# A change to a kernel

A Trainium2 kernel in raw Bass. Each change is traced through the code before it is run; then its result is given, and at the end why.

## The inputs

From the reference program:

~~~python
D_MODEL = 2048
BATCH = 1
SEQ = 256
DEPTH = 2
N_A_LAYERS = max(DEPTH // 2, 1)
N_B_LAYERS = DEPTH - N_A_LAYERS
SSM_EXPAND = 2
D_INNER = SSM_EXPAND * D_MODEL
SSM_HEAD_DIM = 64
SSM_HEADS = D_INNER // SSM_HEAD_DIM
SSM_GROUPS = 8
D_STATE = 128
D_CONV = 4
CHUNK = 128
GN = SSM_GROUPS * D_STATE
CONV_DIM = D_INNER + 2 * GN
D_IN_PROJ = D_INNER + CONV_DIM + SSM_HEADS
ATT_HEAD_DIM = 64
ATT_HEADS = D_MODEL // ATT_HEAD_DIM
KV_HEADS = 4
Q_PER_KV = ATT_HEADS // KV_HEADS
Q_WIDTH = ATT_HEADS * ATT_HEAD_DIM
KV_WIDTH = KV_HEADS * ATT_HEAD_DIM
WINDOW = 128
ROT_DIM = ATT_HEAD_DIM // 4
ROPE_THETA = 500000.0
ALPHA = (2.0 * DEPTH) ** 0.25
BETA = (8.0 * DEPTH) ** -0.25
EPS = 1e-5
DEPTH_2 = 1
N_MIXERS = 2
GRID_W = 64
NA_HEADS = 16
NA_HEAD_DIM = D_MODEL // NA_HEADS
WIN_H = 8
WIN_W = 16
ML_PROJ_FACTOR = 2
ML_INNER = ML_PROJ_FACTOR * D_MODEL
ML_HEADS = 4
ML_HEAD_DIM = ML_INNER // ML_HEADS
ML_QKV_BLOCK = 4
ML_CONV_K = 4
ML_CHUNK = 64
MLP_HIDDEN = 4 * D_MODEL
def setup_inputs(seed=0):
    out = dict(first_inputs(seed))
    for name, value in second_inputs(seed + 1).items():
        if name != "x":
            out[name + "_2"] = value
    return out
def setup_inputs(seed=0):
    import zlib
    import numpy as np
    out = dict(_drawn_inputs(seed))
    spreads = {}
    factors = {'a_conv_b': 5.252,
     'a_norm_w': 7.383,
     'kv_b': 8.0,
     'b_q_bias': 8.0,
     'b_sinks': 8.0,
     'norm_mix_2': 7.775,
     'norm_mlp_2': 9.415,
     'na_q_gain_2': 8.0,
     'na_k_gain_2': 8.0,
     'na_rel_bias_2': 2.903}
    for name, (base, spread) in spreads.items():
        noise = np.random.default_rng([zlib.crc32(name.encode()), seed]).standard_normal(out[name].shape)
        drawn = base * np.exp(spread * noise) if base else spread * noise
        out[name] = __import__('jax').numpy.asarray(drawn.astype(out[name].dtype))
    for name, factor in factors.items():
        out[name] = (out[name] * factor).astype(out[name].dtype)
    return out
~~~

## The kernel

This version passes the check below. Parts that the changes do not touch are left out, as marked.

~~~python
from contextlib import ExitStack
import numpy as np
import concourse.bass as bass
from concourse import mybir
P = 128
D = 2048
T = 256
NT = T // P
KT = D // P
ND = D // 512
D_INNER = 4096
NH_S = 64
NG = 8
HG = NH_S // NG
CONV_DIM = 6144
DT_COL = D_INNER + CONV_DIM
X_COL = D_INNER
B_COL = 2 * D_INNER
C_COL = 2 * D_INNER + NG * P
KVH = 4
QPK = 8
NAH = 16
GRID_W = 64
WIN_H = 8
WIN_W = 16
HID = 8192
QT = 4
ALPHA = float(np.float32(4.0 ** 0.25))
EPS = 1e-5
RMS_EPS = 1e-6
NEG = -1e30
NA_SCALE = float(np.float32(P ** -0.5))
QUANT = 12288.0
ALU = mybir.AluOpType
ACT = mybir.ActivationFunctionType
AX_X = mybir.AxisListType.X
# ... lines 37 to 40 left out
C_NORMW = 96
C_CONV = C_NORMW + 32
C_DTB = C_CONV + 48 * 5
C_ALOG = C_DTB + 1
C_QG = C_ALOG + 1
C_KG = C_QG + 1
C_SINK = C_KG + 1
C_DSK = C_SINK + 32
NCOL = C_DSK + NH_S
K_ID, K_TRI, K_ATT, K_FREQ = 0, 128, 512, 896
NCON = 904
def plan():
    u = []
    def b(tag, w, col):
        return [("B", tag + (i,), w, 4 * i, col) for i in range(4)]
    def out_proj(g):
        return [("B", ("ao", g, nb), "a_w_out", 4 * g, nb * 512) for nb in range(ND)]
# ... lines 58 to 87 left out
def pieces12(x, n):
    out = []
    for _ in range(n):
        step = 2.0 ** (np.floor(np.log2(abs(x))) - 11)
        p = float(np.round(x / step) * step)
        out.append(p)
        x -= p
    return out
class Lines:
    def __init__(self, nc, ctx):
        self.nc, self.ctx = nc, ctx
        self.q = {e: [] for e in ("sync", "act", "dve", "pe", "pool")}
        self.n = {}
    def sem(self, name):
        s = self.ctx.enter_context(self.nc.semaphore(name))
        self.n[name] = 0
        return (name, s)
    def put(self, eng, fn, after, sem=None, by=1):
        waits = {}
        for w in after:
            for name, s, v in (w if isinstance(w, list) else [w]):
                if v > waits.get(name, (s, 0))[1]:
                    waits[name] = (s, v)
        self.q[eng].append((fn, waits, sem, by))
        if sem is None:
            return []
        self.n[sem[0]] += by
        return [(sem[0], sem[1], self.n[sem[0]])]
    def run(self, eng, e):
        seen = {}
        for fn, waits, sem, by in self.q[eng]:
            for name, (s, v) in waits.items():
                if seen.get(name, 0) < v:
                    e.wait_ge(s, v)
                    seen[name] = v
            r = fn(e)
            if sem is not None:
                r.then_inc(sem[1], by)
def stack_kernel(nc, wst, xT, xtok, pos, cols, rows, nabias, consts, out, dbg=None, upto=None):
# ... lines 127 to 129 left out
    NU = len(units)
    scratch = nc.dram_tensor("cum_scratch", [NH_S, T], F32, kind="Internal").ap()
    with ExitStack() as ctx:
        L = Lines(nc, ctx)
        def sb(name, shape, dt=F32):
            return ctx.enter_context(nc.sbuf_tensor(name, shape, dt))
        s_raw = [L.sem(f"s_raw{i}") for i in range(3)]
        s_hi, s_lo, s_mm = L.sem("s_hi"), L.sem("s_lo"), L.sem("s_mm")
        s_act, s_dve, s_pe, s_pool = L.sem("s_act"), L.sem("s_dve"), L.sem("s_pe"), L.sem("s_pool")
# ... lines 139 to 142 left out
        A1h = sb("A1h", [P, KT, T], F32R)
        A1l = sb("A1l", [P, KT, T], F32R)
        A2h = sb("A2h", [P, KT, T], F32R)
        A2l = sb("A2l", [P, KT, T], F32R)
        XR = sb("XR", [P, NT, D])
        CO = sb("CO", [P, NCOL])
        KO = sb("KO", [P, NCON])
        SM = sb("SM", [P, 512])
        W = sb("W", [P, 11904])
        bank = [ctx.enter_context(nc.psum_tensor(f"bank{i}", [P, 512], F32)) for i in range(8)]
        def A(fn, *after):
            return L.put("act", fn, after, s_act)
        def V(fn, *after):
            return L.put("dve", fn, after, s_dve)
        def G(fn, *after):
            return L.put("pool", fn, after, s_pool)
        def M(fn, *after, sig=False):
            return L.put("pe", fn, after, s_pe if sig else None)
        def load_dma(dst, src, sem, *after):
            return L.put("sync", lambda e: e.dma_start(dst, src), after, sem, 16)
        def dma(dst, src, name, *after):
            return load_dma(dst, src, L.sem(name), *after)
        def act(out_, in_, func, *after, **kw):
            return A(lambda e: e.activation(out_, in_, func, **kw), *after)
        def tt(out_, a, b, op, *after):
            return V(lambda e: e.tensor_tensor(out_, a, b, op), *after)
        def ts(out_, a, s1, s2, op0, op1, *after):
            if s2 is None:
                return V(lambda e: e.tensor_scalar(out_, a, s1, None, op0), *after)
            return V(lambda e: e.tensor_scalar(out_, a, s1, s2, op0, op1), *after)
        def stt(out_, a, s, b, op0, op1, *after):
            return V(lambda e: e.scalar_tensor_tensor(out=out_, in0=a, scalar=s, in1=b, op0=op0, op1=op1), *after)
        def ttr(out_, a, b, scale, init, op0, op1, acc, *after):
            return V(lambda e: e.tensor_tensor_reduce(out=out_, in0=a, in1=b, scale=scale, scalar=init,
                                                      op0=op0, op1=op1, accum_out=acc), *after)
        def vcopy(out_, in_, *after):
            return V(lambda e: e.tensor_copy(out_, in_), *after)
        def transpose(out_, in_, *after, sig=False, n=P):
            return M(lambda e: e.transpose(out_, in_, KO[0:n, K_ID:K_ID + n]), *after, sig=sig)
        def mm(out_, lhsT, rhs, start, stop, *after, sig=False):
            return M(lambda e: e.matmul(out_, lhsT, rhs, start=start, stop=stop), *after, sig=sig)
        def rsqrt(dst, src, n, *after):
            return G(lambda e: e.tensor_tensor(dst, src, SM[:, S_MH:S_MH + n], ALU.pow), *after)
        S_MH = 0
        S_COS = 8
        S_SIN = 40
        S_BN = 72
        S_MV = 120
        S_RS = 124
        S_NB = 126
        S_R2 = 128
        S_SS = 130
        S_A = 132
        S_G2N, S_B2N = 160, 176
        S_T = 192
        N_SUM2 = 248 + 4
        main_free = [[], [], [], []]
        side = [bank[4 + i] for i in range(4)]
        side_free = [[] for _ in range(4)]
        nxt_bank = [0]
        nxt_side = [0]
        def side_bank():
            nxt_side[0] += 1
            return nxt_side[0] % 4
        def main_bank():
            b = nxt_bank[0] % 4
            nxt_bank[0] += 1
            return b
        k = V(lambda e: e.memset(W[:, 4096:4096 + 384], 0.0))
        for _ in range(5):
            mm(side[3][:, 0:T], W[:, 4096:4096 + P], W[:, 4096 + P:4096 + P + T], True, True, k)
        raw_tok, hi_tok, lo_tok, mm_tok, w_tok = {}, {}, {}, {}, {}
        def load(u):
            if u < NU:
                raw_tok[u] = load_dma(raw[:, u % 3, :], wst[u], s_raw[u % 3],
                                      *([hi_tok[u - 3], lo_tok[u - 3]] if u >= 3 else []))
        def hi(u):
            if u < NU and u not in hi_tok:
                s = u % 3
                hi_tok[u] = L.put("act", lambda e: e.activation(whi[:, s, :], raw[:, s, :], ACT.Copy),
                                  [raw_tok[u], mm_tok[u - 3]], s_hi)
        def lo(u):
            if u < NU and u not in lo_tok:
                s = u % 3
                lo_tok[u] = L.put("dve", lambda e: e.tensor_tensor(wlo[:, s, :], raw[:, s, :], whi[:, s, :],
                                                                   ALU.subtract),
                                  [raw_tok[u], hi_tok[u], mm_tok[u - 3]], s_lo)
                w_tok[u] = [hi_tok[u] + lo_tok[u]] * 4
        t_mh = V(lambda e: e.memset(SM[:, S_MH:S_MH + 8], -0.5))
        a1_tok = [[[], []] for _ in range(KT)]
        a2_tok = [[[], []] for _ in range(KT)]
        s_x0 = [L.sem(f"s_x0_{k}") for k in range(4)]
        s_w = [[L.sem(f"s_w{u}_{k}") for k in range(4)] for u in range(4)]
        xs_tok, w_piece = [], {}
        def load_piece(u, k):
            w_piece[u, k] = load_dma(raw[:, u % 3, k * 512:(k + 1) * 512], wst[u][:, k * 512:(k + 1) * 512], s_w[u][k],
                                     *([hi_tok[u - 3], lo_tok[u - 3]] if u >= 3 else []))
        def split_piece(u, k, high=True, low=True):
            w_in, wh, wl = (b[:, u % 3, k * 512:(k + 1) * 512] for b in (raw, whi, wlo))
            if high:
                hi_tok[u] = L.put("act", lambda e: e.activation(wh, w_in, ACT.Copy), [w_piece[u, k], mm_tok[u - 3]],
                                  s_hi)
            if low:
                lo_tok[u] = L.put("dve", lambda e: e.tensor_tensor(wl, w_in, wh, ALU.subtract),
                                  [w_piece[u, k], hi_tok[u], mm_tok[u - 3]], s_lo)
                w_tok.setdefault(u, []).append(hi_tok[u] + lo_tok[u])
        def load_x(c):
            xc_tok[c] = dma(W[:, c * 1024:(c + 1) * 1024], xT[:, c * 1024:(c + 1) * 1024], f"s_ld_x{c}")
        def stage_x(c):
            xs = W[:, c * 1024:(c + 1) * 1024]
            h = A1h[:, 4 * c:4 * c + 4, :].rearrange("p k t -> p (k t)")
            low = A1l[:, 4 * c:4 * c + 4, :].rearrange("p k t -> p (k t)")
            th = act(h, xs, ACT.Copy, xc_tok[c])
            tl = tt(low, xs, h, ALU.subtract, xc_tok[c], th)
            for k in range(4 * c, 4 * c + 4):
                a1_tok[k] = [th + tl] * 2
            x_staged.extend(th + tl)
        mm_tok[-1] = mm_tok[-2] = mm_tok[-3] = []
        xc_tok, x_staged = {}, []
        for k in range(4):
            xs_tok.append(load_dma(W[:, k * T:(k + 1) * T], xT[:, k * T:(k + 1) * T], s_x0[k]))
            load_piece(0, k)
        for c in (1, 2):
# ... lines 266 to 269 left out
        for k in range(4):
            x_in = W[:, k * T:(k + 1) * T]
            th = act(A1h[:, k, :], x_in, ACT.Copy, xs_tok[k])
            split_piece(0, k, low=False)
            tl = tt(A1l[:, k, :], x_in, A1h[:, k, :], ALU.subtract, xs_tok[k], th)
            split_piece(0, k, high=False)
            a1_tok[k] = [th + tl] * 2
        for k in range(4):
            load_piece(3, k)
# ... lines 279 to 289 left out
        def load_residual():
            for t in range(NT):
                tk = dma(XR[:, t, :], xtok[:, t, :], f"s_ld_xr{t}")
                for nb in range(ND):
                    xr_tok[t][nb] = tk
        def signalled(fn, after=()):
            return L.put("pe", fn, after, s_mm)
        def a_unit(u, b, ah, al, toks):
            s = u % 3
            o = bank[b][:, 0:T]
            for k in range(KT):
                wh, wl = whi[:, s, k * P:(k + 1) * P], wlo[:, s, k * P:(k + 1) * P]
                w = [w_tok[u][k // 4]] + toks[k] + ([main_free[b]] if k == 0 else [])
                mm(o, wh, ah[:, k, :], k == 0, False, *w)
                mm(o, wh, al[:, k, :], False, False)
                if k < KT - 1:
                    mm(o, wl, ah[:, k, :], False, False)
                else:
                    mm_tok[u] = signalled(lambda e: e.matmul(o, wl, ah[:, k, :], start=False, stop=True))
            return [mm_tok[u]]
        def b_half(u, t, b, ah, al, kt0, toks, first, last, ks=range(4)):
            s = u % 3
            o = bank[b][:, :]
            for k in ks:
                h, low = ah[:, kt0 + k, t * P:(t + 1) * P], al[:, kt0 + k, t * P:(t + 1) * P]
                wh, wl = whi[:, s, k * 512:(k + 1) * 512], wlo[:, s, k * 512:(k + 1) * 512]
                w = [w_tok[u][k], toks[kt0 + k][t]]
                if k == 0 and first:
                    w.append(main_free[b])
                mm(o, h, wh, first and k == 0, False, *w)
                mm(o, low, wh, False, False)
                if k < 3:
                    mm(o, h, wl, False, False)
                else:
                    done = signalled(lambda e, o=o, h=h, wl=wl: e.matmul(o, h, wl, start=False, stop=last))
                    if t == 1:
                        mm_tok[u] = done
                    return done
        def add_to_residual(nb, t, b, done, scale=1.0, factor=None):
            x = XR[:, t, nb * 512:(nb + 1) * 512]
            if factor is not None:
                k = stt(x, bank[b][:, :], factor[:, t:t + 1], x, ALU.mult, ALU.add, done, xr_tok[t][nb], r3_tok[0])
            elif scale == 1.0:
                k = tt(x, bank[b][:, :], x, ALU.add, done, xr_tok[t][nb])
            else:
                k = stt(x, x, scale, bank[b][:, :], ALU.mult, ALU.add, done, xr_tok[t][nb])
            main_free[b] = k
            xr_tok[t][nb] = k
        bn_tok = [[None] * ND for _ in range(NT)]
        def bn_piece(nb, t):
            bn_tok[t][nb] = V(lambda e: e.bn_stats(out=SM[:, S_BN + t * 24 + nb * 6:S_BN + t * 24 + nb * 6 + 6],
                                                   in_=XR[:, t, nb * 512:(nb + 1) * 512]), xr_tok[t][nb])
        ss_tok = [[None] * ND for _ in range(NT)]
        def square_piece(nb, t, junk, *after):
            ss_tok[t][nb] = act(junk, XR[:, t, nb * 512:(nb + 1) * 512], ACT.Square, xr_tok[t][nb], *after,
                                accum_out=SM[:, S_A + 4 * t + nb:S_A + 4 * t + nb + 1])
        def rms_rstd(t, dst, eps):
            k = V(lambda e: e.tensor_reduce(SM[:, S_SS + t:S_SS + t + 1], SM[:, S_A + 4 * t:S_A + 4 * t + 4],
                                            axis=AX_X, op=ALU.add), *ss_tok[t])
            k = ts(SM[:, S_SS + t:S_SS + t + 1], SM[:, S_SS + t:S_SS + t + 1], 1.0 / D, eps, ALU.mult, ALU.add, k)
            return rsqrt(SM[:, dst + t:dst + t + 1], SM[:, S_SS + t:S_SS + t + 1], 1, k, t_mh)
        tr_tok = [None] * ND
        class Turner:
            def __init__(self, norm, src, g, b, wtmp, *after):
                self.norm_piece, self.src, self.g, self.b, self.after = norm, src, g, b, after
                self.tmp = [W[:, wtmp + i * 512:wtmp + (i + 1) * 512] for i in range(2)]
                self.free = [[], []]
                self.n_tok = {}
            def norm(self, n):
                if n < 2 * ND:
                    self.n_tok[n] = self.norm_piece(n // 2, n % 2)
            def turn(self, n):
                c, t = n // 2, n % 2
                tmp = self.tmp[t]
                self.e = []
                for pr in range(2):
                    b = (2 * n + pr) % 4
                    for i in range(2):
                        f = (2 * pr + i) * P
                        pt = transpose(side[b][:, i * P:(i + 1) * P], self.src(t, c)[:, f:f + P], self.n_tok[n],
                                       side_free[b], t_ko, sig=True)
                    for i in range(2):
                        k = 4 * c + 2 * pr + i
                        o, x = tmp[:, (2 * pr + i) * P:(2 * pr + i + 1) * P], side[b][:, i * P:(i + 1) * P]
                        e = self.affine(o, x, k, pr == 1, pt, self.free[t])
                    side_free[b] = e
                    self.e += e
                tr_tok[c] = pt
            def affine(self, o, x, k, on_act, *after):
                g, b = self.g[:, k:k + 1], self.b[:, k:k + 1] if self.b is not None else None
                if on_act:
                    return act(o, x, ACT.Identity, *after, *self.after, scale=g, bias=0.0 if b is None else b)
                if b is None:
                    return ts(o, x, g, None, ALU.mult, ALU.bypass, *after, *self.after)
                return ts(o, x, g, b, ALU.mult, ALU.add, *after, *self.after)
            def halve(self, n):
                c, t = n // 2, n % 2
                tmp = self.tmp[t].rearrange("p (k c) -> p k c", k=4)
                h, low = A1h[:, 4 * c:4 * c + 4, t * P:(t + 1) * P], A1l[:, 4 * c:4 * c + 4, t * P:(t + 1) * P]
                th = act(h, tmp, ACT.Copy, self.e)
                tl = tt(low, tmp, h, ALU.subtract, th, self.e)
                self.free[t] = tl
                for k in range(4 * c, 4 * c + 4):
                    a1_tok[k][t] = th + tl
            def norms(self, c):
                for t in range(NT):
                    self.norm(2 * c + t)
            def quarter(self, c):
                if c >= ND:
                    return
                for pr in range(2):
                    n = 2 * c + pr
                    bk = side[n % 4]
                    for i in range(2):
                        for t in range(NT):
                            pt = transpose(bk[:, i * T + t * P:i * T + (t + 1) * P],
                                           self.src(t, c)[:, (2 * pr + i) * P:(2 * pr + i + 1) * P],
                                           self.n_tok[2 * c + t], side_free[n % 4], sig=True)
                    for i in range(2):
                        k = 4 * c + 2 * pr + i
                        e = self.affine(self.tmp[pr][:, i * T:(i + 1) * T], bk[:, i * T:(i + 1) * T], k,
                                        pr == 1 or c == 1, pt, self.free[pr])
                    side_free[n % 4] = e
                    k = 4 * c + 2 * pr
                    tmp = self.tmp[pr].rearrange("p (k c) -> p k c", k=2)
                    th = act(A1h[:, k:k + 2, :], tmp, ACT.Copy, e)
                    tl = tt(A1l[:, k:k + 2, :], tmp, A1h[:, k:k + 2, :], ALU.subtract, th, e)
                    self.free[pr] = tl
                    a1_tok[k] = a1_tok[k + 1] = [th + tl] * 2
                tr_tok[c] = pt
        def ln_stats(t):
            k = V(lambda e: e.bn_aggr(out=SM[:, S_MV + 2 * t:S_MV + 2 * t + 2],
                                      in_=SM[:, S_BN + 24 * t:S_BN + 24 * t + 24]), *bn_tok[t])
            k = ts(SM[:, S_RS + t:S_RS + t + 1], SM[:, S_MV + 2 * t + 1:S_MV + 2 * t + 2], EPS, None,
                   ALU.add, ALU.bypass, k)
            stat_tok[t] = rsqrt(SM[:, S_RS + t:S_RS + t + 1], SM[:, S_RS + t:S_RS + t + 1], 1, k, t_mh)
        def ln_chunk(c, t):
            x = XR[:, t, c * 512:(c + 1) * 512]
            if t == 1 or c == 0:
                k = ts(x, x, SM[:, S_MV + 2 * t:S_MV + 2 * t + 1], SM[:, S_RS + t:S_RS + t + 1],
                       ALU.subtract, ALU.mult, stat_tok[t], xr_tok[t][c])
            else:
                if c == 1:
                    mean_tok[0] = stt(SM[:, S_NB + t:S_NB + t + 1], SM[:, S_MV + 2 * t:S_MV + 2 * t + 1], -1.0,
                                      SM[:, S_RS + t:S_RS + t + 1], ALU.mult, ALU.mult, stat_tok[t])
                k = act(x, x, ACT.Identity, stat_tok[t], mean_tok[0], xr_tok[t][c],
                        scale=SM[:, S_RS + t:S_RS + t + 1], bias=SM[:, S_NB + t:S_NB + t + 1])
            xr_tok[t][c] = k
            return k
        stat_tok = [None, None]
        mean_tok = [None]
        def layernorm(g, b, wtmp, *after):
            return Turner(ln_chunk, lambda t, c: XR[:, t, c * 512:(c + 1) * 512], g, b, wtmp, *after)
        def affine_residual(layer, wrow, wjunk, *after):
            srow = [L.sem(f"s_row{layer}_{i}") for i in range(2)]
            junk_free = []
            ld = {}
            def rowload(c, *free):
                i = c % 2
                for n in range(2):
                    r = 2 * layer + n
                    ld[c] = load_dma(W[:, wrow + i * 1024 + n * 512:wrow + i * 1024 + (n + 1) * 512],
                                     rows[r:r + 1, c * 512:(c + 1) * 512].partition_broadcast(P), srow[i], *free)
            rowload(0, *after)
            rowload(1, *after)
            yield
            for c in range(ND):
                i = c % 2
                g_r = W[:, wrow + i * 1024:wrow + i * 1024 + 512]
                b_r = W[:, wrow + i * 1024 + 512:wrow + i * 1024 + 1024]
                last = []
                for t in range(NT):
                    x = XR[:, t, c * 512:(c + 1) * 512]
                    m = tt(x, x, g_r, ALU.mult, ld[c], xr_tok[t][c], tr_tok[c])
                    m = tt(x, b_r, x, ALU.add, m)
                    xr_tok[t][c] = m
# ... lines 466 to 477 left out
        W_CUM, W_E = 0, 2048
        W_XDT, W_XD, W_ZS, W_Y = 5120, 6144, 7168, 8192
        W_CBM, W_XF = 9216, 9600
        W_DTS = 11136
# ... lines 482 to 493 left out
            def late(banks, done):
                ps = bank[banks[0]]
                k = act(xf[slot], ps[:, 0:T], ACT.Identity, done[0], xf_free[slot], t_co, x_staged,
                        scale=CO[:, c0 + 3:c0 + 4], bias=CO[:, c0 + 4:c0 + 5])
                for j in (1, 2, 3):
                    k = stt(xf[slot][:, j:], ps[:, 0:T - j], CO[:, c0 + 3 - j:c0 + 4 - j], xf[slot][:, j:],
                            ALU.mult, ALU.add, k, done[0])
                main_free[banks[0]] = k
                def post():
                    xf_tok[slot] = act(xf[slot], xf[slot], ACT.Silu, k)
                return post
            return late
        def dt_stage(banks, done):
# ... lines 507 to 533 left out
            k1 = ts(dh, dl, QUANT, None, ALU.add, ALU.bypass, k)
            k1 = ts(dh, dh, QUANT, None, ALU.subtract, ALU.bypass, k1)
            k = tt(dl, dl, dh, ALU.subtract, k, k1)
            k1 = V(lambda e: e.tensor_tensor_scan(ch, dh, dh, 0.0, ALU.add, ALU.bypass), k1)
            k2 = V(lambda e: e.tensor_tensor_scan(cl, dl, dl, 0.0, ALU.add, ALU.bypass), k)
            cum_dram.append(dma(scratch, ch, "s_cumst", k1))
            yield
            k3 = act(u, cl, ACT.Exp, k2, scale=-1.0)
# ... lines 542 to 544 left out
            yield
            for i, (src, kk) in enumerate(((dt, k3), (a, k4), (ch, k1))):
                for t in range(NT):
                    o = side[1][:, (2 * i + t) * n:(2 * i + t + 1) * n]
                    pt = transpose(o, src[:, t * P:(t + 1) * P], kk, t_ko, side_free[1], sig=True, n=n)
            yield
            k = vcopy(W[:, W_DTS:W_DTS + 384], side[1][:, 0:384], pt)
            side_free[1] = k
            dts_tok.append(k)
        def per_head(ap):
            return ap.unsqueeze(2).broadcast_to([P, HG, 64])
        def cum_load(g):
            if g < NG:
                cum_tok[g] = dma(W[:, W_CUM:W_CUM + 2048],
                                 scratch.rearrange("h t -> (h t)").unsqueeze(0)[:, g * 2048:(g + 1) * 2048]
                                 .partition_broadcast(P), f"s_cum{g}", cum_dram[0], cum_free[0], x_staged)
        cum_tok = {}
        cum_free = [[]]
        def ssd(g):
            cum = W[:, W_CUM:W_CUM + 2048]
            E = W[:, W_E:W_E + 3072]
# ... lines 566 to 569 left out
            def differences(heads):
                for h in heads:
                    c = W_DTS + 256 + g * HG + h
                    act(E[:, h * 384:h * 384 + T], cum[:, h * T:(h + 1) * T], ACT.Relu,
                        cum_tok[g], dts_tok[0], m_free[0], scale=-1.0, bias=W[:, c:c + 1])
                    dif[h] = act(E[:, h * 384 + T:(h + 1) * 384], cum[:, h * T + P:(h + 1) * T], ACT.Relu,
                                 scale=-1.0, bias=W[:, c + 64:c + 65])
                    cum_free[0] = dif[h]
            def decays(hh):
                e4 = E[:, hh * 1536:(hh + 1) * 1536]
                return act(e4, e4, ACT.Exp, dif[4 * hh + 3], scale=-1.0)
            def masked(hh, e):
                m = E[:, hh * 1536:(hh + 1) * 1536].rearrange("p (h c) -> p h c", h=4)
                return tt(m, m, mask_t.unsqueeze(1).broadcast_to([P, 4, 384]), ALU.mult, e, kcb)
            def heads_out(hh, m):
                for h in range(4 * hh, 4 * hh + 4):
                    xdt = [W[:, W_XDT + t * 512 + h * 64:W_XDT + t * 512 + (h + 1) * 64] for t in range(NT)]
                    mh = E[:, h * 384:(h + 1) * 384]
                    mm(side[0][:, h * 64:(h + 1) * 64], mh[:, 0:P], xdt[0], True, True,
                       m, xd_tok[0], xd_tok[1], side_free[0], side_free[1])
                    mm(side[1][:, h * 64:(h + 1) * 64], mh[:, P:T], xdt[0], True, False)
                    k = mm(side[1][:, h * 64:(h + 1) * 64], mh[:, T:384], xdt[1], False, True, sig=True)
                return k
            def by_head(ap):
                return ap.rearrange("p (h c) -> p h c", h=HG)
            y = [W[:, W_Y + t * 512:W_Y + (t + 1) * 512] for t in range(NT)]
            for step_n in range(13 + late):
                differences(plan_dif.get(step_n, ()))
                if step_n == (5 if g == 1 else 3):
                    bk = 2
                    mm(side[bk][:, 0:T], xf[0][:, 0:P], xf[1], True, True, xf_tok[0], xf_tok[1], side_free[bk])
                    pt = mm(side[bk][:, T:T + P], xf[0][:, P:T], xf[1][:, P:T], True, True, sig=True)
                    xf_free[0] = xf_free[1] = pt
                    kcb = side_free[bk] = tt(mask_t, side[bk][:, 0:384], tri, ALU.mult, pt, t_ko, cbm_free[0])
# ... lines 604 to 710 left out
        SMR = sb("SMR", [P, 16], F32R)
        rope_tok = []
        rope_last = [[]]
        def rope(x, nh, *after):
            x16 = x[:, :, :, 0:16]
            u = SM[:, 256:256 + 32 * nh].rearrange("p (t h c) -> p t h c", t=NT, h=nh)
            cs = SM[:, S_COS:S_COS + 32].rearrange("p (t o c) -> p t o c", t=NT, o=1).broadcast_to([P, NT, nh, 16])
            sn = SM[:, S_SIN:S_SIN + 32].rearrange("p (t o c) -> p t o c", t=NT, o=1).broadcast_to([P, NT, nh, 16])
            k1 = tt(u[:, :, :, 0:8], x16[:, :, :, 8:16], sn[:, :, :, 0:8], ALU.mult, rope_tok[0], rope_last[0], *after)
            k2 = tt(u[:, :, :, 8:16], x16[:, :, :, 0:8], sn[:, :, :, 8:16], ALU.mult)
            k = tt(x16, x16, cs, ALU.mult, k1, k2)
            rope_last[0] = tt(x16, x16, u, ALU.add, k)
            return rope_last[0]
        W_KT, W_V, W_QTK, W_QT, W_O, W_GS = 0, 1024, 1536, 2560, 3584, 4608
        W_S, W_QB, W_KVB = 6656, 10880, 11392
        W_KD = 9728
# ... lines 727 to 736 left out
        def start_attention():
            k = tr_tok[0]
            att["kvb"] = dma(W[:, W_KVB:W_KVB + 512], rows[5:6, 0:512].partition_broadcast(P), "s_kvb", k)
            att["qb"] = load_dma(W[:, W_QB:W_QB + 512], rows[4:5, 0:512].partition_broadcast(P), s_qb, k)
        def kv_evac(t):
            def f(b, done):
                k_in = bank[b][:, 0:256].rearrange("p (h c) -> p h c", h=KVH)
                v_in = bank[b][:, 256:512].rearrange("p (h c) -> p h c", h=KVH)
                kb = W[:, W_KVB:W_KVB + 256].rearrange("p (h c) -> p h c", h=KVH)
                vb = W[:, W_KVB + 256:W_KVB + 512].rearrange("p (h c) -> p h c", h=KVH)
                att["kd"][t] = tt(kd[:, t, :, 0, :], k_in, kb, ALU.add, done, att["kvb"])
                att["v"][t] = tt(vk[:, t, :, :], v_in, vb, ALU.add, done)
                main_free[b] = att["v"][t]
                if t == 1:
                    spawn("kT", k_turn())
            return f
        def k_turn():
            k = rope(kd[:, :, :, 0, :], KVH, att["kd"][0], att["kd"][1])
            k = vcopy(kd[:, :, :, 1, :], kd[:, :, :, 0, :], k)
            yield
            for i in range(2):
                for h in (2 * i, 2 * i + 1):
                    for t in range(NT):
                        pt = transpose(side[2 + i][:, (h % 2) * T + t * P:(h % 2) * T + (t + 1) * P],
                                       kd[:, t, h, :, :].rearrange("p w c -> p (w c)"), k, side_free[2 + i], sig=True)
                dst = kT[:, 2 * i:2 * i + 2, :].rearrange("p h t -> p (h t)")
                att["kT"] = side_free[2 + i] = act(dst, side[2 + i][:, :], ACT.Copy, pt)
            att["kd_free"] = pt
        def q_evac(j, t):
            def f(b, done):
                att["q"][t] = tt(qtk[:, t, :], bank[b][:, :], W[:, W_QB:W_QB + 512], ALU.add, done, att["qb"],
                                 att["q_free"])
                main_free[b] = att["q"][t]
                if t == 1:
                    if j + 1 < KVH:
                        att["qb"] = load_dma(W[:, W_QB:W_QB + 512],
                                             rows[4:5, (j + 1) * 512:(j + 2) * 512].partition_broadcast(P), s_qb,
                                             att["q"][0], att["q"][1])
                    spawn(f"att{j}", attention(j))
            return f
        S_M, S_SUM, S_ESK = 200, 216, 232
        def attention(j):
# ... lines 779 to 790 left out
            S = W[:, W_S:W_S + 3072].rearrange("p (h c) -> p h c", h=QPK)
            cuts = ((0, P), (P, 384))
            mt, neg, e, pv = {}, {}, {}, {}
            def scores(hh):
# ... lines 795 to 811 left out
                att["qT_free"] = ps
            def two(col, r):
                return SM[:, col:col + 16].rearrange("p (c h) -> p c h", c=2)[:, :, 2 * r:2 * r + 2]
            def exps(r):
# ... lines 816 to 827 left out
            def normalised(r):
                sums = two(S_SUM, r)
                kr = tt(sums, sums, two(S_ESK, r), ALU.add, e[r, "x"])
                kr = V(lambda e_: e_.reciprocal(sums, sums), kr)
                for h in (2 * r, 2 * r + 1):
                    for c, (a, b) in enumerate(cuts):
                        k = ts(S[:, h, a:b], S[:, h, a:b], SM[:, S_SUM + 8 * c + h:S_SUM + 8 * c + h + 1], None,
                               ALU.mult, ALU.bypass, kr)
                    e[h] = k
                att["m_free"][r] = k
            def turn(r):
                for h in (2 * r, 2 * r + 1):
                    bk = side_bank()
                    for i in range(3):
                        pt = transpose(side[bk][:, i * P:(i + 1) * P], S[:, h, i * P:(i + 1) * P], e[h],
                                       side_free[bk], sig=True)
                    if h % 2:
                        k = vcopy(S[:, h, :], side[bk][:, 0:384], pt)
                    else:
                        k = act(S[:, h, :], side[bk][:, 0:384], ACT.Copy, pt)
                    pv[h] = side_free[bk] = k
            def values(r):
                bk = side_bank()
                two = ((2 * r, 0), (2 * r + 1, 64))
                w = [pv[2 * r], pv[2 * r + 1], att["v"][0], att["v"][1], side_free[bk]]
                for h, c in two:
                    mm(side[bk][c:c + 64, 0:T], vk[:, 0, j, :], S[:, h, 0:T], True, False, *w)
                for h, c in two:
                    po = mm(side[bk][c:c + 64, P:T], vk[:, 1, j, :], S[:, h, T:384], False, True, sig=True)
                att["S_free"][2 * r] = att["S_free"][2 * r + 1] = po
                side_free[bk] = att["o"][j, r] = act(oT[:, r, :], side[bk][:, 0:T], ACT.Copy, po, att["o_free"][r // 2])
# ... lines 859 to 875 left out
        def g_evac(j, i):
            def late(banks, done):
                att["gs"][j, i] = act(gs[j % 2][:, i, :], bank[banks[0]][:, 0:T], ACT.Silu, done[0],
                                      att["gs_free"][j % 2])
                main_free[banks[0]] = att["gs"][j, i]
                if i == 3 and j < KVH - 1:
                    spawn(f"gt{j}", gate_stage(j))
            return late
        def gated(j, i):
            two = gs[j % 2][:, i:i + 2, :]
            k = tt(two, oT[:, i:i + 2, :], two, ALU.mult, *[att[n][j, r] for n in ("o", "gs") for r in (i, i + 1)])
            att["o_free"][i // 2] = k
            yield
            kk = 4 * j + i
            th = act(A2h[:, kk:kk + 2, :], two, ACT.Copy, k)
            tl = tt(A2l[:, kk:kk + 2, :], two, A2h[:, kk:kk + 2, :], ALU.subtract, th, k)
            a2_tok[kk] = a2_tok[kk + 1] = [th + tl] * 2
            att["gs_free"][j % 2] = th + tl
        def gate_stage(j):
            yield
            drain(f"att{j}")
            yield from gated(j, 0)
            yield
            yield from gated(j, 2)
        N_V, N_K, N_Q, N_KT, N_QT, N_S, N_PT, N_B, N_J = 0, 2048, 3072, 4096, 5120, 6144, 8192, 9216, 11264
# ... lines 901 to 909 left out
        N_SS, N_RR, N_M, N_SUM = 200, 216, 232, 240
        S_QGS, S_R2SQ = 248, 250
        def bias_load(h):
            i = h % 4
            na["bias", h] = load_dma(W[:, N_B + i * 512:N_B + (i + 1) * 512],
                                     nabias[h].rearrange("p t c -> p (t c)"), s_nb[i], na["b_free"][i], tr_tok[0])
        def start_neighbour():
            for h in range(4):
                bias_load(h)
            na["qgs"] = ts(SM[:, S_QGS:S_QGS + 1], CO[:, C_QG:C_QG + 1], NA_SCALE, None, ALU.mult, ALU.bypass, t_co)
        def rms_of_x2():
            k = [rms_rstd(t, S_R2, RMS_EPS) for t in range(NT)]
            yield
            na["r2"] = k[0] + k[1]
            na["r2sq"] = tt(SM[:, S_R2SQ:S_R2SQ + 2], SM[:, S_R2:S_R2 + 2], SM[:, S_R2:S_R2 + 2], ALU.mult, *k)
# ... lines 925 to 980 left out
        def neighbour(j):
# ... lines 982 to 984 left out
            S = [W[:, N_S + i * 512:N_S + (i + 1) * 512] for i in range(4)]
            PT = [W[:, N_PT + i * 512:N_PT + (i + 1) * 512] for i in range(2)]
# ... lines 987 to 1007 left out
            def exps(h):
                for t in range(NT):
                    c = 2 * h + t
                    k = act(S[h][:, t * T:(t + 1) * T], S[h][:, t * T:(t + 1) * T], ACT.Exp, sm[h],
                            bias=SM[:, N_M + c:N_M + c + 1], accum_out=SM[:, N_SUM2 + c:N_SUM2 + c + 1])
                ex[h] = k
# ... lines 1014 to 1073 left out
        M_TMP, M_R, M_H, M_HB = 2048, 4096, 5120, 6144
# ... lines 1075 to 1093 left out
        def upb_evac(t):
            hb = W[:, M_HB + t * 512:M_HB + (t + 1) * 512]
            def f(b, done):
# ... lines 1097 to 1099 left out
                def turned():
                    yield
                    for i in range(4):
                        pt = transpose(side[t][:, i * P:(i + 1) * P], hb[:, i * P:(i + 1) * P], k, side_free[t], sig=True)
                    ps = side[t][:, :].rearrange("p (k c) -> p k c", k=4)
                    h, low = A2h[:, 0:4, t * P:(t + 1) * P], A2l[:, 0:4, t * P:(t + 1) * P]
                    th = act(h, ps, ACT.Copy, pt)
                    tl = tt(low, ps, h, ALU.subtract, th)
                    side_free[t] = tl
                    for i in range(4):
                        a2_tok[i][t] = th + tl
                spawn(f"upb{t}", turned())
            return f
        def up_evac(i):
            def late(banks, done):
# ... lines 1115 to 1120 left out
                def post():
                    th = act(A2h[:, i, :], hh, ACT.Copy, k)
                    tl = tt(A2l[:, i, :], hh, A2h[:, i, :], ALU.subtract, th)
                    h_free[i % 4] = tl
                    a2_tok[i] = [th + tl] * 2
                return post
            return late
        return_taps = []
        def tap(name, ap, *after):
            if dbg and name in dbg:
                return_taps.append(dma(dbg[name], ap, "s_dbg_" + name, *after))
        gens = {}
        def spawn(name, gen):
            gens[name] = gen
        def step(only=None):
            for n in list(gens) if only is None else [n for n in only if n in gens]:
                try:
                    next(gens[n])
                except StopIteration:
                    del gens[n]
        def drain(name):
            if name in gens:
                for _ in gens.pop(name):
                    pass
        def handlers(tag):
            kind = tag[0]
            if kind == "dt":
                def late(banks, done):
                    spawn("dt", dt_stage(banks, done))
                    next(gens["dt"])
# ... lines 1151 to 1162 left out
                def ev(t):
                    def f(b, done):
                        zs_tok[t] = act(zs[:, t, :], bank[b][:, :], ACT.Silu, done, zs_free[t], x_staged)
                        main_free[b] = zs_tok[t]
                    return f
                return dict(acts="a1", ev=ev, n=4)
            if kind == "ao":
                g, nb = tag[1], tag[2]
                def ev(t):
                    def f(b, done):
                        add_to_residual(nb, t, b, done, ALPHA if g == 0 else 1.0)
                        if nb == ND - 1 and t == 1:
                            a2_free[g % 2] = done
                        return stats_post(nb, t, "ln") if g == NG - 1 else None
                    return f
                return dict(acts="a2", kt0=4 * (g % 2), ev=ev, n=1, before=[f"ssd{g}"])
# ... lines 1179 to 1185 left out
            if kind == "q":
                j = tag[1]
                h = dict(acts="a1", ev=lambda t: q_evac(j, t), n=4)
                if tag[1:] == (0, 0):
                    h["start"] = lambda: spawn("aff0", affine_residual(0, W_S, None, tr_tok[ND - 1]))
                return h
            if kind == "g":
                return dict(acts="a1", late=g_evac(tag[1], tag[2]))
            if kind in ("bo", "no"):
                nb, i = tag[1], tag[2]
                def ev(t):
                    def f(b, done):
                        add_to_residual(nb, t, b, done, ALPHA if kind == "bo" else 1.0)
                        return stats_post(nb, t, "ln" if kind == "bo" else "rms")
                    return f
                h = dict(acts="a2", ev=ev, n=4)
                if nb == 0:
                    h["before"] = [f"att{i}", f"gt{i}", f"gate0"] if kind == "bo" else [f"na{i}"]
                return h
            if kind in ("nv", "nk", "nq"):
# ... lines 1206 to 1208 left out
                    def pre():
                        k1 = tt(SM[:, S_G2N:S_G2N + 16], CO[:, C_LNG1:C_LNG1 + 16], CO[:, C_NMIX:C_NMIX + 16],
                                ALU.mult, t_co)
                        k2 = tt(SM[:, S_B2N:S_B2N + 16], CO[:, C_LNB1:C_LNB1 + 16], CO[:, C_NMIX:C_NMIX + 16],
                                ALU.mult, t_co)
                        return layernorm(SM[:, S_G2N:S_G2N + 16], SM[:, S_B2N:S_B2N + 16], N_PT, k1, k2)
# ... lines 1215 to 1217 left out
                if tag == ("nv", 0, 3):
                    def aff():
                        yield from affine_residual(1, N_S, N_J, tr_tok[ND - 1])
                        yield from rms_of_x2()
                    h["start"] = lambda: spawn("r2", aff())
                return h
            if kind == "upb":
                return dict(acts="a1", ev=upb_evac, n=4)
            if kind == "up":
                return dict(acts="a1", late=up_evac(tag[2]))
            if kind == "down":
                sq, nb = tag[1], tag[2]
                def ev(t):
                    def f(b, done):
                        add_to_residual(nb, t, b, done, factor=SM[:, S_R2SQ:S_R2SQ + 2])
                        if sq == QT - 1:
                            load_dma(out[t][:, nb * 512:(nb + 1) * 512], XR[:, t, nb * 512:(nb + 1) * 512], s_out,
                                     xr_tok[t][nb])
                    return f
                return dict(acts="a2", ev=ev, n=4)
            raise AssertionError(tag)
        def stats_post(nb, t, which):
            class Post:
                def __call__(self):
                    if which == "ln":
                        bn_piece(nb, t)
                    elif t == 1:
                        spawn(f"x3_{nb}", mlp_operand(nb))
                def more(self):
                    if nb == ND - 1:
                        ln_stats(t)
            return Post()
        pending = []
        turner = None
        nblk = []
        for u in range(NU):
            kind, tag = units[u][0], units[u][1]
            h = handlers(tag)
            nxt = handlers(units[u + 1][1]) if u + 1 < NU else {}
            a, toks = ((A1h, A1l), a1_tok) if h["acts"] == "a1" else ((A2h, A2l), a2_tok)
            posts = [f() for f in pending]
            pending = []
            if "pre" in h:
                turner.turn(0)
                for _ in range(5):
                    mm(side[3][:, 0:T], KO[:, 0:P], KO[:, 0:T], True, True, side_free[3])
                for p in posts:
                    p()
                    p.more()
                turner.halve(0)
                turner.norm(2)
                hi(u + 2)
                turner.norm(1)
                turner.norm(3)
                nblk = [main_bank(), main_bank()]
                b_half(u, 0, nblk[0], *a, 0, toks, True, False, ks=(0,))
                turner.turn(1)
                b_half(u, 0, nblk[0], *a, 0, toks, True, False, ks=(1, 2, 3))
                turner.halve(1)
                lo(u + 1)
                turner.quarter(1)
                turner.norms(2)
                b_half(u, 1, nblk[1], *a, 0, toks, True, False)
                lo(u + 2)
                load(u + 4)
                load(u + 5)
                step()
                continue
            if u == 1:
                for k in range(4):
                    split_piece(3, k)
            hi(u + 2)
            if "pre" not in nxt and not (turner and tag[-1] < 3):
                lo(u + 2)
            if u == 6:
                load_residual()
            for p in posts:
                if p:
                    p()
            for n in h.get("before", ()):
                drain(n)
            if "start" in h:
                h["start"]()
            if kind == "A":
                b = main_bank()
                done = a_unit(u, b, *a, toks)
                pending.append(lambda h=h, b=b, done=done: h["late"]([b], done))
            else:
                n = h["n"]
                i = tag[-1] if n == 4 else 0
                if i == 0:
                    nblk = [main_bank(), main_bank()]
                kt0 = h.get("kt0", 4 * i)
                first, last = i == 0, i == n - 1
                if u == 0:
                    for k in range(4):
                        for t in range(NT):
                            b_half(u, t, nblk[t], *a, kt0, toks, first, last, ks=(k,))
                else:
                    done0 = b_half(u, 0, nblk[0], *a, kt0, toks, first, last)
                    if last:
                        p = h["ev"](0)(nblk[0], done0)
                        if p:
                            p()
                            if "pre" in nxt:
                                p.more()
                        if "pre" in nxt:
# ... lines 1325 to 1333 left out
                    if last:
                        pending.append(lambda h=h, b=nblk[1], done=done1: h["ev"](1)(b, done))
                        if "pre" not in nxt:
                            turner = None
# ... lines 1338 to 1349 left out
        if L.n["s_out"]:
            return_taps.append([(s_out[0], s_out[1], L.n["s_out"])])
        for n in return_taps:
            L.put("sync", lambda e: e.nop(), [n])
        blk = ctx.enter_context(nc.Block())
        @blk.sync
        def _(e):
            L.run("sync", e)
        @blk.scalar
        def _(e):
            L.run("act", e)
        @blk.vector
        def _(e):
            L.run("dve", e)
        @blk.gpsimd
        def _(e):
            L.run("pool", e)
        @blk.tensor
        def _(e):
            L.run("pe", e)
def layout(i):
    def f(a):
        return np.asarray(a)
# ... lines 1373 to 1376 left out
    for n, u in enumerate(units):
        w = weights[u[2]]
        if u[0] == "A":
            c = u[3]
            m = min(P, w.shape[1] - c)
            wst[n].reshape(P, KT, P)[:, :, :m] = w[:, c:c + m].reshape(KT, P, m).transpose(1, 0, 2)
        else:
            k, c = u[3], u[4]
            wst[n].reshape(P, 4, 512)[...] = w[k * P:(k + 4) * P, c:c + 512].reshape(4, P, 512).transpose(1, 0, 2)
# ... lines 1386 to 1390 left out
    def fcols(v):
        return v.reshape(-1, P).T
# ... lines 1393 to 1432 left out
def kernel(**inputs):
    import concourse.bacc as _bacc
    from concourse import mybir as _mybir
    from concourse.bass_utils import run_bass_kernel_spmd as _run
    nc = _bacc.Bacc("TRN2", target_bir_lowering=False, num_devices=1)
    arrays = layout(inputs)
    args = [nc.dram_tensor(k, a.shape, _mybir.dt.from_np(a.dtype), kind="ExternalInput").ap()
            for k, a in arrays.items()]
    out = nc.dram_tensor("out", (NT, P, D), _mybir.dt.float32, kind="ExternalOutput").ap()
    stack_kernel(nc, *args, out)
    r = _run(nc, [arrays], core_ids=[0])
    return r.results[0]["out"].reshape(1, T, D)
~~~

## The check

Each version is built for the chip and then run in the instruction-level simulator with its race detector on. The run must end, and the outputs must be finite and agree with the reference within bounds. A version can fail by a data race, a semaphore race, a deadlock, NaN or inf, wrong values, a read of memory that it has not written, or a refusal by the build. The simulator fills memory that was never written with NaN and refuses most reads of bytes that still belong to an earlier tile.

## Change 1, to the kernel above

~~~diff
--- before.py
+++ after.py
@@ -397,26 +397,34 @@
             def quarter(self, c):
                 if c >= ND:
                     return
+                pt = {}
+                for i in (0, 2, 1, 3):
+                    n = (2 * c + i % 2) % 4
+                    for t in range(NT):
+                        tr_tok[c] = transpose(side[n][:, (i // 2) * T + t * P:(i // 2) * T + (t + 1) * P],
+                                              self.src(t, c)[:, i * P:(i + 1) * P],
+                                              self.n_tok[2 * c + t], side_free[n] if i < 2 else [], sig=True)
+                    pt[i % 2] = tr_tok[c]
+                e = [None] * 4
+                for i in range(4):
+                    n, half, pr = (2 * c + i % 2) % 4, i // 2, i // 2
+                    e[i] = self.affine(self.tmp[pr][:, (i % 2) * T:(i % 2 + 1) * T],
+                                       side[n][:, half * T:(half + 1) * T], 4 * c + i, i % 2 == 1 or c == 1,
+                                       pt[i % 2], self.free[pr])
+                    if i == 3:
+                        side_free[(2 * c) % 4], side_free[(2 * c + 1) % 4] = e[2], e[3]
+                    if i == 1 or i == 3:
+                        k = 4 * c + 2 * pr
+                        two = self.tmp[pr].rearrange("p (k c) -> p k c", k=2)
+                        th = act(A1h[:, k:k + 2, :], two, ACT.Copy, e[i - 1], e[i])
+                        a1_tok[k] = a1_tok[k + 1] = [th] * 2
                 for pr in range(2):
-                    n = 2 * c + pr
-                    bk = side[n % 4]
-                    for i in range(2):
-                        for t in range(NT):
-                            pt = transpose(bk[:, i * T + t * P:i * T + (t + 1) * P],
-                                           self.src(t, c)[:, (2 * pr + i) * P:(2 * pr + i + 1) * P],
-                                           self.n_tok[2 * c + t], side_free[n % 4], sig=True)
-                    for i in range(2):
-                        k = 4 * c + 2 * pr + i
-                        e = self.affine(self.tmp[pr][:, i * T:(i + 1) * T], bk[:, i * T:(i + 1) * T], k,
-                                        pr == 1 or c == 1, pt, self.free[pr])
-                    side_free[n % 4] = e
                     k = 4 * c + 2 * pr
-                    tmp = self.tmp[pr].rearrange("p (k c) -> p k c", k=2)
-                    th = act(A1h[:, k:k + 2, :], tmp, ACT.Copy, e)
-                    tl = tt(A1l[:, k:k + 2, :], tmp, A1h[:, k:k + 2, :], ALU.subtract, th, e)
+                    two = self.tmp[pr].rearrange("p (k c) -> p k c", k=2)
+                    th = a1_tok[k][0]
+                    tl = tt(A1l[:, k:k + 2, :], two, A1h[:, k:k + 2, :], ALU.subtract, th, e[2 * pr], e[2 * pr + 1])
                     self.free[pr] = tl
                     a1_tok[k] = a1_tok[k + 1] = [th + tl] * 2
-                tr_tok[c] = pt
         def ln_stats(t):
             k = V(lambda e: e.bn_aggr(out=SM[:, S_MV + 2 * t:S_MV + 2 * t + 2],
                                       in_=SM[:, S_BN + 24 * t:S_BN + 24 * t + 24]), *bn_tok[t])
@@ -1266,7 +1274,6 @@
                     p.more()
                 turner.halve(0)
                 turner.norm(2)
-                hi(u + 2)
                 turner.norm(1)
                 turner.norm(3)
                 nblk = [main_bank(), main_bank()]
@@ -1276,6 +1283,7 @@
                 turner.halve(1)
                 lo(u + 1)
                 turner.quarter(1)
+                hi(u + 2)
                 turner.norms(2)
                 b_half(u, 1, nblk[1], *a, 0, toks, True, False)
                 lo(u + 2)
~~~

### Trace

1. The diff, hunk by hunk.
- Hunk 1 rewrites `Turner.quarter`. It touches the bank index `n` into `side`, the transposes, `tr_tok[c]`, `pt`, the engine choice in `affine`, `self.tmp[pr]`, `self.free[pr]`, `side_free`, `A1h`, `A1l`, `a1_tok`, and counts on `s_pe`, `s_act`, `s_dve`.
- Hunk 2 removes `hi(u + 2)` after `turner.norm(2)` in the "pre" branch (ScalarE queue, `whi` slot (u+2)%3, `s_hi`).
- Hunk 3 puts `hi(u + 2)` after `turner.quarter(1)`.

2. Layout of the transposes. With c = 1, `n = (2 * c + i % 2) % 4` gives side[2] for i = 0, 2 and side[3] for i = 1, 3. With c = 2 it gives side[0] and side[1]; with c = 3, side[2] and side[3]. Chunk i goes to columns `(i // 2) * T + t * P`: i = 0, 1 at 0..255, i = 2, 3 at 256..511, inside the 512 columns. The reader takes `side[n][:, half * T:(half + 1) * T]` with half = i // 2 and feature index `4 * c + i`. It writes `tmp[pr]` at `(i % 2) * T`, so `tmp[pr]` holds k = 4c+2pr and 4c+2pr+1, as `A1h[:, k:k + 2, :]` needs. Indices and shapes agree.

3. Does a reader meet a TensorE write in its bank? The order (0, 2, 1, 3) leaves `pt[0]` as the last transpose of i = 2 and `pt[1]` as the last of i = 3. Each affine waits on `pt[i % 2]`. The Trainium skill, "PSUM — Partial Sum Buffer", states that matmuls start and complete in program order, so `pt` covers all four writes to that bank. `side_free[n] if i < 2 else []` is enough because i = 0 and i = 1 are the first writers of each bank, and the later transposes follow a waited one on TensorE. Closed by `pt[i % 2]`.

4. Do two engines read one bank? The flag is `i % 2 == 1 or c == 1`. For c = 2, 3 the even bank is read only by VectorE (e[0], e[2]) and the odd bank only by ScalarE (e[1], e[3]). For c = 1 all four are on ScalarE. One reader engine per bank, so no collision. `side_free` becomes e[2] and e[3], the last readers. For c = 2, 3, e[0] and e[2] stand next to each other on VectorE; e[1], th0, e[3] follow on ScalarE. The released token is the later read on the same FIFO queue, on the same semaphore, so its count includes the earlier read. The `th` and `tl` instructions touch only SBUF.

5. Read after write on `tmp`. For c = 2: VectorE queue e0, e2, tl0, tl1; ScalarE queue e1, th0, e3, th1. th0 waits `e[0], e[1]`, th1 waits `e[2], e[3]`, both with explicit semaphores even on their own engine. `th = a1_tok[k][0]` returns th0 for k = 8 and th1 for k = 10, since `[th] * 2` was stored for that k and nothing traced in between stores it again. `tl` waits `th, e[2 * pr], e[2 * pr + 1]`. The final `a1_tok` is `th + tl`. Every byte of `two` is written by two affines before the first read.

6. Write after read on `tmp`. Each affine waits on `self.free[pr]`, which is unchanged until the last loop, so it is the previous `tl`. That `tl` waited on its `th`, so both earlier readers are done. For c = 1 in the "pre" branch, `free[0]` comes from `halve(0)` and `free[1]` from `halve(1)`, and `pr = i // 2` picks the matching one. Closed by `self.free[pr] = tl`.

7. `tr_tok[c]` ends as the last transpose (i = 3, t = 1), the last reader of `XR` chunk c, which `affine_residual` waits on. The writes to `A1h` and `A1l` follow the transposes, which follow earlier matmuls on TensorE; th0 waits e[1], hence `pt[1]`, which is later than the old wait.

8. Banks on entry to `quarter(1)`. `turn(1)` uses b = 2, 3: side[2] is read by VectorE (pr = 0), side[3] by ScalarE, and `side_free[b] = e`. The i = 0 and i = 1 transposes wait on these. The warm-up matmuls into side[3] stand before `turn(1)` on TensorE and never involve a reader.

9. Cycles within `quarter`. TensorE waits on `n_tok` and `side_free`, all traced earlier. Every wait in `L.put` is a token already returned, so it points to an earlier traced instruction; queues run in trace order. No cycle can form, including the eight transposes now standing before any affine.

10. The moved `hi(u + 2)`: are its tokens ready? It needs `raw_tok[u + 2]` and `mm_tok[u - 1]`, both present at the old, earlier place. Who reads `hi_tok[u + 2]` between the two places? `lo(u + 1)` reads `hi_tok[u + 1]`, set in iteration u − 1 by `hi(u + 2)`. The `b_half(u, ...)` calls read `w_tok[u]`. `lo(u + 2)` and `load(u + 5)` (waits `hi_tok[u + 2], lo_tok[u + 2]`) come after the new place. `load(u + 4)` needs u + 1. No missing key.

11. `s_hi` counts. No other `hi` is traced between the old and new places, so values keep their order, and only ScalarE increments `s_hi`. `lo(u + 2)` waits the right count. The write into `whi` slot (u+2)%3 = (u−1)%3 waits `mm_tok[u - 1]`, and the later load into `raw` slot (u+2)%3 waits `hi_tok[u + 2]`.

12. Does any ScalarE instruction lose a wait it inherited from `hi(u + 2)`? `run` keeps `seen` per queue, so the instructions now ahead of it no longer sit behind `mm_tok[u - 1]` and `raw_tok[u + 2]`. `halve(0)` stood ahead already. `norm(1)` and `norm(3)` have t = 1 and go to VectorE. The pr = 1 affines of `turn(1)` wait on `pt`, a transpose traced after all matmuls of unit u − 1, so that order is implied. `halve(1)`'s `th` waits `self.e`, and the affines of `quarter(1)` wait `pt`. None reads `raw`. The new neighbours are th1 before it and the `norms(2)` activation on `XR` after it; they share no bytes with `whi` or `raw`.

13. Legality and space. The operands are of the same kinds: VectorE `ts` with one PSUM tensor input and pointer scalars, ScalarE activation from PSUM. No allocation or semaphore is added. The calls of `quarter(2)` and `quarter(3)` lie in lines left out of the unit loop and are not guessed at; the pair of banks per c, (2c)%4 and (2c+1)%4, is what they were.

14. Weighing. No step reaches a failure. The riskiest new accesses are the mixed-engine writes into one `tmp[pr]` and the i = 2, 3 transposes without a `side_free` wait. The first is closed by `act(A1h[:, k:k + 2, :], two, ACT.Copy, e[i - 1], e[i])` and the waits of `tl`; the second by the i = 0, 1 transposes waiting on `side_free[n]` ahead of them, and by `side_free[...] = e[2], e[3]`. The version should pass.

Verdict before the run: it passes the check (chance of passing: 88 in 100).

### Result

The version passed the check.

## Why change 1 passed

A near version failed with a data race:

~~~text
PsumBankConflict: PSUM bank conflict (core 0): Activation READ(bank6) and the earlier PE WRITE(bank6) both use PSUM bank 6, partitions 0-31, and nothing orders them: the earlier instruction is PE instruction #4266 and engine Activation is only synchronized with PE instructions through #4262.
Prior Instruction I-12031 :  PE Matmult out=[dt.float32@bank6_set+384:[[512, 128], [1, 128]]] in=[dt.float32@KO_set:[[904, 128], [1, 128]], dt.float32@XR_set+2816:[[4096, 128], [1, 128]]] start_tensor_calc=True stop_tensor_calc=True is_transpose=True tile_size=(128, 128) tile_position=(0, 0)  update:S[s_pe]++1
[cut]
~~~

From that version to this one:

~~~diff
--- before.py
+++ after.py
@@ -398,6 +398,6 @@
                 if c >= ND:
                     return
-                pt = []
-                for i in range(4):
+                pt = {}
+                for i in (0, 2, 1, 3):
                     n = (2 * c + i % 2) % 4
                     for t in range(NT):
@@ -405,5 +405,5 @@
                                               self.src(t, c)[:, i * P:(i + 1) * P],
                                               self.n_tok[2 * c + t], side_free[n] if i < 2 else [], sig=True)
-                    pt.append(tr_tok[c])
+                    pt[i % 2] = tr_tok[c]
                 e = [None] * 4
                 for i in range(4):
@@ -411,5 +411,5 @@
                     e[i] = self.affine(self.tmp[pr][:, (i % 2) * T:(i % 2 + 1) * T],
                                        side[n][:, half * T:(half + 1) * T], 4 * c + i, i % 2 == 1 or c == 1,
-                                       pt[i], self.free[pr])
+                                       pt[i % 2], self.free[pr])
                     if i == 3:
                         side_free[(2 * c) % 4], side_free[(2 * c + 1) % 4] = e[2], e[3]
~~~

The rewrite of `Turner.quarter` packs two chunks into one PSUM bank: i and i + 2 share `side[(2 * c + i % 2) % 4]`, at columns 0..255 and 256..511. It holds because each affine waits on `pt[i % 2]`, and `pt[i % 2] = tr_tok[c]` ends as the last transpose into that bank (i = 2 or i = 3, t = 1).

The near version waited on `pt[i]`, the last transpose of the chunk itself. In its order 0, 1, 2, 3 the read for i = 0 was ordered only after the second of eight transposes, while i = 2 still wrote the same bank. The message fits: bank6 is `side[2]`, `bank6_set+384` is i = 2, t = 1, and `XR_set+2816` = 2048 + 512 + 256 gives c = 1, where all four affines run on ScalarE. The reader is `e[0]`: only `e[0]` and `e[2]` read that bank, and `e[2]` waited on the named write itself. #4262 and #4266 lie four apart, as do `pt[0]` (i = 0, t = 1) and the transpose of i = 2, t = 1.

The rule is in the message and in the Trainium skill, "PSUM — Partial Sum Buffer": two engines in one bank and quadrant collide even at disjoint columns, so the guard goes by bank. The kernel before the change gave each `pr` one bank and waited on its last `pt`. The order (0, 2, 1, 3) likely only lets the even bank finish earlier (not run separately).

The trace in hindsight. Step 3 decided it: `pt[0]` and `pt[1]` end as the last transposes into their banks, and each affine waits on `pt[i % 2]`. The near version's message confirms that this line closes the risk. Step 13 rested on left-out lines for the calls of `quarter(2)` and `quarter(3)` and said so; step 10 took the earlier presence of `raw_tok[u + 2]` partly from the left-out end of the unit loop. The pass settles both in the simulator, and also the waits lost by moving `hi(u + 2)` in step 12; behaviour on a chip is not run.

To carry over. When a change packs several transposes or matmul outputs into one PSUM bank, check that each ScalarE or VectorE reader waits on the last TensorE write into that bank, not just on the write of its own columns.
